# A change to a kernel

A Trainium2 kernel in raw Bass. Each change is traced through the code before it is run; then its result is given, and at the end why.

## The inputs

From the reference program:

~~~python
D_MODEL = 1024
BATCH = 1
SEQ = 512
DEPTH = 1
GDN_HEADS = 8
GDN_HEAD_DIM = 128
GDN_WIDTH = GDN_HEADS * GDN_HEAD_DIM
SSD_HEADS = 16
SSD_HEAD_DIM = 64
SSD_WIDTH = SSD_HEADS * SSD_HEAD_DIM
SSD_GROUPS = 2
SSD_STATE = 128
BC_WIDTH = SSD_GROUPS * SSD_STATE
MIX_WIDTH = GDN_WIDTH + SSD_WIDTH
CONV_K = 7
CHUNK = 64
N_EXPERTS = 16
EXPERT_FF = 512
EC_FACTOR = 2
EPS = 1e-6
DT_MIN = 1e-3
DT_MAX = 0.1
CONV_CH = 3 * GDN_WIDTH + SSD_WIDTH + 2 * BC_WIDTH
GATE_CH = GDN_WIDTH + SSD_WIDTH
SCALAR_CH = 4 * GDN_HEADS + 2 * SSD_HEADS
PROJ_OUT = CONV_CH + GATE_CH + SCALAR_CH
F32 = jnp.float32
DEPTH_2 = 2
HEAD_DIM = 64
MLA_HEADS = 6
MLA_NOPE = 64
MLA_ROPE = 32
MLA_V = 64
MLA_Q_LORA = 256
MLA_KV_LORA = 128
NSA_HEADS = 6
NSA_KV_HEADS = 2
NSA_GROUP = NSA_HEADS // NSA_KV_HEADS
NSA_BRANCHES = 3
CMP_LEN = 32
CMP_STRIDE = 16
CMP_HIDDEN = 128
SEL_LEN = 64
SEL_TOPK = 16
WINDOW = 512
SB_HEADS = 4
D_MIX = MLA_HEADS * MLA_V + NSA_HEADS * HEAD_DIM + SB_HEADS * HEAD_DIM
def setup_inputs(seed=0):
    out = dict(first_inputs(seed))
    for name, value in second_inputs(seed + 1).items():
        if name != "x":
            out[name + "_2"] = value
    return out
def setup_inputs(seed=0):
    import zlib
    import numpy as np
    out = dict(_drawn_inputs(seed))
    spreads = {}
    factors = {'conv_b': 3.464,
     'gdn_norm_w': 4.628,
     'ssd_D': 6.873,
     'ssd_norm_w': 3.528,
     'norm2_w': 3.378,
     'ffn1_norm_2': 4.707,
     'mix_norm_2': 4.656,
     'mla_q_norm_2': 8.0,
     'mla_kv_norm_2': 8.0,
     'nsa_gate_bias_2': 5.224,
     'nsa_cmp_pos_k_2': 8.0,
     'ffn2_norm_2': 5.405,
     'final_norm_2': 8.184,
     'nsa_cmp_pos_v_2': 4.308}
    for name, (base, spread) in spreads.items():
        noise = np.random.default_rng([zlib.crc32(name.encode()), seed]).standard_normal(out[name].shape)
        drawn = base * np.exp(spread * noise) if base else spread * noise
        out[name] = __import__('jax').numpy.asarray(drawn.astype(out[name].dtype))
    for name, factor in factors.items():
        out[name] = (out[name] * factor).astype(out[name].dtype)
    return out
~~~

## The kernel

This version passes the check below. Parts that the changes do not touch are left out, as marked.

~~~python
from contextlib import ExitStack, contextmanager
import concourse.bass as bass
import numpy as np
from concourse import mybir
F32 = mybir.dt.float32
F32R = mybir.dt.float32r
BF16 = mybir.dt.bfloat16
U8 = mybir.dt.uint8
ALU = mybir.AluOpType
ACT = mybir.ActivationFunctionType
AX = mybir.AxisListType.X
P = 128
T = 512
D = 1024
KD = D // P
NT = T // P
SLAB = 2048
SLOTS = 4
EPS = 1e-6
GH = 8
SH = 16
SG = 2
GK = 7
NG = GH + SH
NE = 16
EF = 512
CAP = 64
FF = 2816
FT = FF // P
LAYERS = 2
MASKED = -1e30
class Buffers:
    pass
class Sems:
    def __init__(self, handles):
        self.free = list(handles)
    def __call__(self, n=None):
        if n is None:
            return self.free.pop(0)
        return [self.free.pop(0) for _ in range(n)]
@contextmanager
def stage(nc, m, name):
    with nc.Block(name) as block:
        yield block, Sems(m.signals)
    nc.all_engine_barrier(sems_to_clear=range(m.signals[0].num, m.signals[-1].num + 1))
class Chain:
    def __init__(self, eng, sem):
        self.eng, self.sem, self.n = eng, sem, 0
    def __call__(self, ins):
        ins.then_inc(self.sem, 1)
        self.n += 1
        self.eng.wait_ge(self.sem, self.n)
def cut(buf, at, *shape):
    n = int(np.prod(shape))
    flat = buf[:, at:at + n]
    if len(shape) == 1:
        return flat
    names = "abcd"[:len(shape)]
    return flat.rearrange(f"p ({' '.join(names)}) -> p {' '.join(names)}", **dict(zip(names, shape)))
def tok(t):
    return slice(t * P, (t + 1) * P)
def slab_landed(pe, landed, i):
    pe.wait_ge(landed[i % SLOTS], 16 * (i // SLOTS + 1))
def product(pe, out, weights, moving, n=KD):
# ... lines 65 to 70 stand in the diff
def norm_stage(nc, m, name, src, gain, dst, tiles=KD, width=D):
    with stage(nc, m, name) as (block, sem):
        squared, summed, rooted, mean, chain = sem(5)
        sq = cut(m.norm_tmp, 0, 2, T)
        rstd = cut(m.norm_tmp, 2 * T, T)
        @block.scalar
        def _(act):
            for k in range(tiles):
                if k >= 2:
                    act.wait_ge(summed, k - 1)
                act.activation(sq[:, k % 2, :], src[:, k, :], ACT.Square).then_inc(squared, 1)
            act.wait_ge(mean, 1)
            act.activation(rstd, rstd, ACT.Sqrt).then_inc(rooted, 1)
        @block.tensor
        def _(pe):
            for k in range(tiles):
                pe.wait_ge(squared, k + 1)
                pe.matmul(m.ps[:, 0, :], m.ones, sq[:, k % 2, :], start=(k == 0),
                          stop=(k == tiles - 1)).then_inc(summed, 1)
        @block.vector
        def _(dve):
            dve.wait_ge(summed, tiles)
            dve.tensor_scalar(rstd, m.ps[:, 0, :], 1.0 / width, EPS, ALU.mult, ALU.add).then_inc(mean, 1)
            dve.wait_ge(rooted, 1)
            link = Chain(dve, chain)
            link(dve.reciprocal(rstd, rstd))
            for k in range(tiles):
                dve.scalar_tensor_tensor(dst[:, k, :], src[:, k, :], gain[:, k:k + 1], rstd,
                                         ALU.mult, ALU.mult)
def square_tiles(act, m, tmp, renewed, squared, folded):
    for k in range(KD):
        act.wait_ge(renewed, k + 1)
        if k >= 3:
            act.wait_ge(folded, k - 2)
        act.activation(m.squares if k == 0 else tmp[:, k % 2, :], m.resid[:, k, :], ACT.Square)\
            .then_inc(squared, 1)
def fold_squares(pool, m, tmp, squared, folded):
    for k in range(1, KD):
        pool.wait_ge(squared, k + 1)
        if k >= 2:
            pool.wait_ge(folded, k - 1)
        pool.tensor_tensor(m.squares, m.squares, tmp[:, k % 2, :], ALU.add).then_inc(folded, 1)
def resid_norm_stage(nc, m, name, gain, dst, renew=False):
    by_pool = () if renew else (2, 5, 7)
    by_dve = [k for k in range(KD) if k not in by_pool]
    with stage(nc, m, name) as (block, sem):
        gained, summed, mean, rooted, inverted, renewed, squared, folded = sem(8)
        rstd = cut(m.norm_tmp, 0, T)
        sq = cut(m.norm_tmp, 0, 2, T)
        @block.tensor
        def _(pe):
            pe.matmul(m.ps[:, 0, :], m.ones, m.squares, start=True, stop=True).then_inc(summed, 1)
        @block.scalar
        def _(act):
            for k in range(3):
# ... lines 126 to 153 left out
def ffn_stage(nc, m, name, gain, slabs, scale):
    with ExitStack() as ctx:
        def sb(what, *shape, dt=F32R):
            return ctx.enter_context(nc.sbuf_tensor(f"{name}_{what}", [P, *shape], dt))
# ... lines 158 to 165 left out
        with stage(nc, m, name) as (block, sem):
            landed, piece_in = sem(2), sem(pieces)
            hi_done, split, gated, used, scaled, taken, silued, multiplied, hid_hi_done, hidden = sem(10)
# ... lines 169 to 195 left out
            def _(act):
# ... lines 197 to 210 left out
                def up(n, q=None):
                    q = n if q is None else q
                    act.wait_ge(scaled, n + 1)
# ... lines 214 to 218 left out
                    w_part(ups + j + 2, j if q is None else q)
                ups_then_downs(act, up, down, lambda j: down(j, 0), downs - 2)
                square_tiles(act, m, gates, renewed, squared, folded)
            @block.vector
            def _(dve):
                def w_part(i, q):
                    dve.wait_ge(hi_done, i + pieces)
                    dve.tensor_tensor(w_lo[:, q, :], raw[:, q, :], w_hi[:, q, :].bitcast(F32), ALU.subtract)\
                        .then_inc(split, 1)
                dve.wait_ge(summed, 1)
                dve.tensor_scalar(rstd, m.ps[:, 7, :], 1.0 / D, EPS, ALU.mult, ALU.add).then_inc(mean, 1)
                for j in range(pieces):
                    dve.wait_ge(hi_done, j + 1)
                    dve.tensor_tensor(w_lo[:, 0, piece(j)], raw[:, 0, piece(j)],
                                      w_hi[:, 0, piece(j)].bitcast(F32), ALU.subtract).then_inc(split, 1)
                    for k in (2 * j, 2 * j + 1):
                        dve.wait_ge(x_hi_done, k + 1)
                        dve.scalar_tensor_tensor(x_lo[:, k, :], m.resid[:, k, :], gain[:, k:k + 1],
                                                 x_hi[:, k, :].bitcast(F32), ALU.mult, ALU.subtract)\
                            .then_inc(x_done, 1)
                w_part(1, 1)
                dve.wait_ge(rooted, 1)
                dve.reciprocal(rstd, rstd).then_inc(inverted, 1)
                dve.wait_ge(inverted, 1)
                def up(n, q=None):
                    q = n if q is None else q
                    dve.wait_ge(gated, n + 1)
                    dve.tensor_tensor(gates[:, q, :], m.ps[:, 2 * q, :], rstd, ALU.mult).then_inc(scaled, 1)
                    dve.wait_ge(used, n + 1)
                    if not isinstance(n, int) or n >= 1:
                        dve.wait_ge(hidden, n)
                    dve.tensor_tensor(lift, m.ps[:, 2 * q + 1, :], rstd, ALU.mult).then_inc(taken, 1)
                    w_part(n + 2, q)
                    dve.wait_ge(silued, n + 1)
                    dve.wait_ge(taken, n + 1)
                    dve.tensor_tensor(lift, lift, gates[:, q, :], ALU.mult)\
                        .then_inc(multiplied, 1)
                    dve.wait_ge(hid_hi_done, n + 1)
                    dve.tensor_tensor(hid_lo[:, n, :], lift, hid_hi[:, n, :].bitcast(F32),
                                      ALU.subtract).then_inc(hidden, 1)
                def down(j, q=None):
                    w_part(ups + j + 2, j if q is None else q)
                ups_then_downs(dve, up, down, lambda j: down(j, 0), downs - 2)
                for o in range(KD):
                    dve.wait_ge(banked, o + 1)
                    dve.scalar_tensor_tensor(m.resid[:, o, :], m.ps[:, o, :], scale, m.resid[:, o, :],
                                             ALU.mult, ALU.add).then_inc(renewed, 1)
            @block.gpsimd
            def _(pool):
                fold_squares(pool, m, gates, squared, folded)
            @block.tensor
            def _(pe):
                def parts(out, w, q, x, start, stop):
                    pairs = ((w_hi, x[0]), (w_hi, x[1]), (w_lo, x[0]))
                    for a, (wp, xp) in enumerate(pairs):
# ... lines 274 to 279 stand in the diff
                        at = k * 2 * P + part * P
                        return parts(m.ps[:, 2 * q + part, :], slice(at, at + P), q,
                                     (x_hi[:, k, :], x_lo[:, k, :]), k == 0, k == KD - 1)
                    if isinstance(n, int) and n == 0:
                        for k in range(KD):
                            pe.wait_ge(split, k // 2 + 1)
                            pe.wait_ge(x_done, k + 1)
                            for part, done in ((0, gated), (1, used)):
                                ins = one(k, part)
                                if k == KD - 1:
                                    ins.then_inc(done, 1)
                        return
                    pe.wait_ge(split, n + pieces)
                    if not isinstance(n, int) or n >= 2:
                        pe.wait_ge(taken, n - 1)
                    for part, done in ((0, gated), (1, used)):
                        for k in range(KD):
                            ins = one(k, part)
                        ins.then_inc(done, 1)
                def down(j, q=None, final=False):
                    q = j if q is None else q
                    first = isinstance(j, int) and j == 0
                    pe.wait_ge(split, ups + j + pieces)
                    pe.wait_ge(hidden, 2 * j + 2)
                    for o in (4, 5, 6, 7, 0, 1, 2, 3) if first else range(KD):
                        if first and o == 0:
                            pe.wait_ge(taken, ups)
                        for r in range(2):
                            k = 2 * j + r
                            ins = parts(m.ps[:, o, :], slice(r * D + o * P, r * D + (o + 1) * P), q % 2,
                                        (hid_hi[:, k, :], hid_lo[:, k, :]), first and r == 0, final and r == 1)
                        if final:
                            ins.then_inc(banked, 1)
                    if not final:
                        ins.then_inc(used, 1)
                ups_then_downs(pe, up, down, lambda j: down(j, 0, True))
def three_parts(pe, out, a, b, start, stop):
    pe.matmul(out, a[0], b[0], start=start, stop=False)
    pe.matmul(out, a[0], b[1], start=False, stop=False)
    return pe.matmul(out, a[1], b[0], start=False, stop=stop)
def down_stage(nc, m, name, slabs, first, src, tiles, scale):
    n_slabs = tiles // 2
    with ExitStack() as ctx:
        def sb(what, *shape):
            return ctx.enter_context(nc.sbuf_tensor(f"{name}_{what}", [P, *shape], F32R))
        w_hi, w_lo = sb("w_hi", 2, SLAB), sb("w_lo", 2, SLAB)
        s_hi, s_lo = sb("s_hi", 2, 2, T), sb("s_lo", 2, 2, T)
        with stage(nc, m, name) as (block, sem):
            landed = sem(SLOTS)
            hi_done, split, used, banked, renewed, squared, folded = sem(7)
            sq = cut(m.norm_tmp, 0, 2, T)
            @block.sync
            def _(sp):
                for i in range(n_slabs):
                    if i >= SLOTS:
                        sp.wait_ge(split, 2 * (i - SLOTS + 1))
                    sp.dma_start(m.ring[:, i % SLOTS, :], slabs[first + i]).then_inc(landed[i % SLOTS], 16)
            @block.scalar
            def _(act):
                for i in range(n_slabs):
                    q = i % 2
                    if i >= 2:
                        act.wait_ge(used, i - 1)
                    act.activation(s_hi[:, q, :, :], src[:, 2 * i:2 * i + 2, :], ACT.Copy).then_inc(hi_done, 1)
                    slab_landed(act, landed, i)
                    act.activation(w_hi[:, q, :], m.ring[:, i % SLOTS, :], ACT.Copy).then_inc(hi_done, 1)
                square_tiles(act, m, sq, renewed, squared, folded)
            @block.gpsimd
            def _(pool):
                fold_squares(pool, m, sq, squared, folded)
            @block.vector
            def _(dve):
                for i in range(n_slabs):
                    q = i % 2
                    dve.wait_ge(hi_done, 2 * i + 1)
                    dve.tensor_tensor(s_lo[:, q, :, :], src[:, 2 * i:2 * i + 2, :],
                                      s_hi[:, q, :, :].bitcast(F32), ALU.subtract).then_inc(split, 1)
                    dve.wait_ge(hi_done, 2 * i + 2)
                    dve.tensor_tensor(w_lo[:, q, :], m.ring[:, i % SLOTS, :], w_hi[:, q, :].bitcast(F32),
                                      ALU.subtract).then_inc(split, 1)
                for o in range(KD):
                    dve.wait_ge(banked, o + 1)
                    dve.scalar_tensor_tensor(m.resid[:, o, :], m.ps[:, o, :], scale, m.resid[:, o, :],
# ... lines 363 to 368 stand in the diff
                    for o in range(KD):
                        for r in range(2):
                            at = slice(r * D + o * P, r * D + (o + 1) * P)
                            ins = three_parts(pe, m.ps[:, o, :], (w_hi[:, q, at], w_lo[:, q, at]),
                                              (s_hi[:, q, r, :], s_lo[:, q, r, :]), i == 0 and r == 0,
                                              final and r == 1)
                        if final:
                            ins.then_inc(banked, 1)
                    if not final:
                        ins.then_inc(used, 1)
def constants():
    k, j = np.arange(P)[:, None], np.arange(P)[None, :]
    c = {
        "ident": k == j, "ones": np.ones((P, P)),
        "upto_f": k <= j, "after_f": k > j,
        "upto_b": k >= j, "after_b": k < j,
        "causal": np.where(j <= k, 0.0, MASKED),
    }
    pos = np.arange(T, dtype=np.float32)
    def rope(rot, starts, width):
        half = rot // 2
        turn = np.zeros((P, P), np.float32)
        cos, sin = np.ones((P, T), np.float32), np.zeros((P, T), np.float32)
        freq = np.float32(500000.0) ** (-np.arange(half, dtype=np.float32) / np.float32(half))
        ang = (pos[None, :] * freq[:, None]).astype(np.float32)
        for s in starts:
            for r in range(half):
                turn[s + half + r, s + r] = -1.0
                turn[s + r, s + half + r] = 1.0
            cos[s:s + half] = cos[s + half:s + rot] = np.cos(ang)
            sin[s:s + half] = sin[s + half:s + rot] = np.sin(ang)
        return turn, cos, sin
    c["turn_mla"], c["cos_mla"], c["sin_mla"] = rope(32, [64], 96)
    c["turn_nsa"], c["cos_nsa"], c["sin_nsa"] = rope(16, [0, 64], 128)
    q = np.arange(T)
    ncmp = T // 16 - 1
    end = np.arange(ncmp + 1) * 16 + 31
    cm = np.where(end[None, :] <= q[:, None], 0.0, MASKED).reshape(NT, P, ncmp + 1)
    c["cmp_mask"] = cm.transpose(1, 0, 2).reshape(P, -1)
    c["cmp_any"] = (q >= 31).astype(np.float32).reshape(NT, P).T
    c["slot"] = np.broadcast_to(np.arange(CAP), (P, CAP))
    lane = np.arange(P)
    side, direction = lane // 16 % 2, lane % 16 // 8
    c["lane"] = np.stack([(side == s) & (direction == d) for d in range(2) for s in range(2)], 1)
    levels = []
    for b in (1, 2, 4, 8, 16, 32, 64):
        low = (k // (2 * b) == j // (2 * b)) & (k % (2 * b) >= b) & (j % (2 * b) < b)
        levels.append((low, low.T))
    bytes_ = np.concatenate([mask for pair in levels for mask in pair], 1).astype(np.float32)
    return {n: np.ascontiguousarray(v, np.float32) for n, v in c.items()}, bytes_
def scalars_stage(nc, m, io):
    s = m.scal
    raw = cut(m.work, 0, NT, 4 * GH + 2 * SH)
    w = cut(m.work, 256, KD, 4 * GH + 2 * SH)
    bias, a_log = cut(m.work, 768, 64), cut(m.work, 832, 48)
# ... lines 424 to 426 left out
    with stage(nc, m, "scalars") as (block, sem):
# ... lines 428 to 434 left out
        def _(pe):
# ... lines 436 to 440 left out
            for t in range(NT):
# ... lines 442 to 444 left out
                ins = pe.matmul(m.ps[:, 5, t * 48:t * 48 + 48], m.ones, flat["g"][:, t, :], start=True,
# ... lines 446 to 541 left out
def gdn_heads(nc, m, io):
# ... lines 543 to 558 left out
    both = [o[:, hh, :, :].rearrange("p t i -> p (t i)") for hh in range(2)]
    back = [o[:, 2 + hh, :, :].rearrange("p t i -> p (t i)") for hh in range(2)]
    chains = [(d, hh) for d in range(2) for hh in range(2)]
    upto, after = (m.upto_f, m.upto_b), (m.after_f, m.after_b)
# ... lines 563 to 574 left out
    with stage(nc, m, "gdn") as (block, sem):
# ... lines 576 to 608 left out
        def _(pe):
# ... lines 610 to 618 left out
            def lengths(p):
# ... lines 620 to 623 left out
                for n in range(4):
                    pe.wait_ge(squared, 4 * p + n + 1)
                    pe.matmul(m.ps[:, 4 + n, :], m.ones, flat(sq[:, n, :, :]), start=True, stop=True)\
                        .then_inc(summed, 1)
            def out(q):
                pe.wait_ge(dec_done, min(4 * q + 8, 4 * pairs))
                for hh in range(2):
                    pe.wait_ge(o_squared, 2 * q + hh + 1)
                    pe.matmul(m.ps[:, 6 + hh, :], m.ones, back[hh], start=True, stop=True).then_inc(o_summed, 1)
# ... lines 633 to 696 left out
            def tokens(p):
# ... lines 698 to 703 left out
                for i, (d, hh) in enumerate(chains):
                    pe.wait_ge(laid_g, 4 * p + i + 1)
                    pe.matmul(m.ps[:, 2 * i, :], m.ones, flat(gu[:, i, :, :]), start=True, stop=True)\
# ... lines 707 to 709 left out
                for i in range(4):
                    pe.wait_ge(laid_b, 4 * p + i + 1)
                    pe.wait_ge(decayed, 8 * p + i + 1)
                    pe.matmul(m.ps[:, i, :], m.ones, flat(kb[:, i, :, :]), start=True, stop=True)\
# ... lines 714 to 975 left out
def ssd_group(nc, m, io, g):
# ... lines 977 to 979 left out
    def piece(*shape):
        p = cut(w, at[0], *shape)
        at[0] += int(np.prod(shape))
# ... lines 983 to 991 left out
    upto, after = (m.upto_f, m.upto_b), (m.after_f, m.after_b)
# ... lines 993 to 1052 left out
    with stage(nc, m, "ssd_heads") as (block, sem):
# ... lines 1054 to 1064 left out
        def _(pe):
            for j in range(5):
                for n in range(4 * j, 4 * j + 4) if j < 4 else ():
# ... lines 1068 to 1072 left out
                    pe.matmul(m.ps[:, 2 * (n % 2), :], m.ones, flat, start=True, stop=True).then_inc(decays, 1)
# ... lines 1074 to 1125 left out
    with stage(nc, m, "ssd_norm") as (block, sem):
# ... lines 1127 to 1136 left out
        def _(pe):
            for i in range(4):
                pe.wait_ge(squared, i + 1)
                ins = pe.matmul(m.ps[:, 0, :], m.ones, sq[:, i, :], start=(i == 0), stop=(i == 3))
# ... lines 1141 to 1395 left out
C_Q, C_KV, K_PE, N_Q, N_KC, N_KS, N_KW, N_VC, S_Q, S_K, TILES2 = 0, 2, 3, 4, 7, 8, 9, 10, 11, 13, 15
V_SEL, V_WIN, V_SB = 0, 2 * HD, 4 * HD
@contextmanager
def mixer2_memory(nc, m):
    with ExitStack() as ctx:
        def sb(what, *shape):
            return ctx.enter_context(nc.sbuf_tensor(f"mix2_{what}", [P, *shape], F32))
        b = Buffers()
        b.col = m.col
        m.ring = sb("ring", SLOTS, SLAB)
        m.norm_tmp = sb("norm_tmp", 3 * T)
        b.projected = sb("projected", TILES2 * T)
        b.f = cut(b.projected, 0, TILES2, T)
        b.v = sb("values", NT, T)[:, :, :]
        b.gates = sb("gates", NT, GATES)[:, :, :]
        yield b
@contextmanager
def heads_memory(nc, m, b):
    with nc.sbuf_tensor("mix2_probs", [P, 8192], F32) as o, \
            nc.sbuf_tensor("mix2_work", [P, 10752], F32) as w:
        b.swapped = cut(w, 0, 2, T)
        b.stats = cut(w, 2048, 8, 4)
        b.kc, b.vc = cut(w, 2080, 2, 32), cut(w, 2144, 2, HD)
        b.hidden, b.tmp = cut(w, 2272, 4 * NCMP), cut(w, 2400, 4 * NCMP)
        b.q, b.k, b.v_mla = cut(w, 2560, MLA_H, T), cut(w, 5632, MLA_H, T), cut(w, 8704, NT, MLA_H * HD)
        b.sb = [[cut(w, at, NT, T) for at in (2560, 4608, 6656)],
                [cut(b.projected, 0, NT, T), cut(b.projected, 2048, NT, T), cut(w, 8704, NT, T)]]
        b.prob = cut(o, 0, 2, 2, 10 * P)
        b.prob_t = cut(m.ring[:, :, :].rearrange("p s n -> p (s n)"), 0, 2, 2, 10 * P)
        b.cmp_prob, b.cmp_t = cut(o, 5120, NSA_H * NT, NCMP), cut(o, 5888, 2, T)
        b.cmp_stats = cut(o, 6912, 2, NSA_H * NT)
        b.blocks = cut(o, 4096, 2, CMP_LEN, 2 * NCMP)
        b.turn_tmp = cut(o, 6144, 2, T)
        yield
LAYER_COLS = (("ffn1", KD), ("mix", KD), ("ffn2", KD), ("q_norm", 2), ("kv_norm", 1), ("pos_k", CMP_LEN),
              ("pos_v", CMP_LEN), ("w2_k", HD), ("w2_v", HD))
LAYER_WIDTH = sum(w for _, w in LAYER_COLS)
def tile_scale(n):
    return HD ** -0.5 if N_Q <= n < N_KC else 1.0
def project2(nc, m, b, slabs):
    n_slabs = 10
    x = m.ring[:, 2:4, :].rearrange("p s n -> p (s n)").rearrange("p (k t) -> p k t", k=KD)
    with ExitStack() as ctx:
        def sb(what, *shape):
            return ctx.enter_context(nc.sbuf_tensor(f"project_{what}", [P, *shape], F32R))
        x_hi, x_lo = sb("x_hi", KD, T), sb("x_lo", KD, T)
        w_hi, w_lo = sb("w_hi", 2, SLAB), sb("w_lo", 2, SLAB)
        with stage(nc, m, "mix_project") as (block, sem):
            landed = sem(2)
            x_hi_done, x_done, hi_done, split, projected, read_v, read_a = sem(7)
            @block.sync
            def _(sp):
                for i in range(n_slabs):
                    if i >= 2:
                        sp.wait_ge(split, i - 1)
# ... lines 1451 to 1456 stand in the diff
                    return w_hi[:, i % 2, lo:lo + width], w_lo[:, i % 2, lo:lo + width]
                for n in range(TILES2 + 1):
                    i, at = n // 2, n % 2 * P
                    pe.wait_ge(split, i + 1)
                    if n >= 4:
                        pe.wait_ge(read_a if n % 2 else read_v, (n - 4) // 2 + 1)
                    if n < TILES2:
                        for k in range(KD):
                            if n == 0:
                                pe.wait_ge(x_done, k + 1)
                            ins = three_parts(pe, m.ps[:, n % 4, :], ws(i, k, at), xs(k), k == 0, k == KD - 1)
                    else:
                        for t in range(NT):
                            for k in range(KD):
                                ins = three_parts(pe, m.ps[:, 3, t * GATES:(t + 1) * GATES], xs(k, tok(t)),
                                                  ws(i, k, at, GATES), k == 0, k == KD - 1)
                    ins.then_inc(projected, 1)
                for i in (8, 9):
                    pe.wait_ge(split, i + 1)
                    for t in range(NT):
                        for k in range(4):
                            ins = three_parts(pe, m.ps[:, 4 + t, :], xs(4 * (i - 8) + k, tok(t)),
                                              ws(i, k, 0, T, 4), i == 8 and k == 0, i == 9 and k == 3)
                        if i == 9:
                            ins.then_inc(projected, 1)
            @block.scalar
            def _(act):
                def hi_part(i):
                    act.wait_ge(landed[i % 2], 16 * (i // 2 + 1))
                    if i >= 2:
                        act.wait_ge(projected, 2 * (i - 1))
                    act.activation(w_hi[:, i % 2, :], m.ring[:, i % 2, :], ACT.Copy).then_inc(hi_done, 1)
                hi_part(0)
                for k in range(KD):
                    act.activation(x_hi[:, k, :], x[:, k, :], ACT.Copy).then_inc(x_hi_done, 1)
                hi_part(1)
                for i in range(n_slabs - 2):
                    n = 2 * i + 1
                    if n < TILES2:
                        act.wait_ge(projected, n + 1)
                        act.activation(b.f[:, n, :], m.ps[:, n % 4, :], ACT.Copy, scale=tile_scale(n)).then_inc(read_a, 1)
                    hi_part(i + 2)
                act.wait_ge(read_v, 9)
                act.activation(b.gates, b.gates, ACT.Sigmoid)
                for t in (1, 3):
                    act.wait_ge(projected, TILES2 + 2 + t)
                    act.activation(b.v[:, t, :], m.ps[:, 4 + t, :], ACT.Copy)
            @block.vector
            def _(dve):
                def lo_part(i):
                    dve.wait_ge(hi_done, i + 1)
                    dve.tensor_tensor(w_lo[:, i % 2, :], m.ring[:, i % 2, :], w_hi[:, i % 2, :].bitcast(F32),
                                      ALU.subtract).then_inc(split, 1)
                lo_part(0)
                for k in range(KD):
# ... lines 1512 to 1528 left out
def rope_stage(nc, m, name, tiles, tmp, after=None):
    with stage(nc, m, name) as (block, sem):
        turned, read, scaled, chain, done, swapped = sem(6)
        @block.tensor
        def _(pe):
            for n, (x, turn, _, _) in enumerate(tiles):
                if n >= 4:
                    pe.wait_ge(read, n - 3)
                rows = x.shape[0]
# ... lines 1538 to 1540 left out
        def _(pool):
            for n, (x, _, cos, _) in enumerate(tiles):
                pool.wait_ge(turned, n + 1)
                pool.tensor_tensor(x, x, cos[0:x.shape[0]], ALU.mult).then_inc(scaled, 1)
        @block.vector
        def _(dve):
            for n, (x, _, _, sin) in enumerate(tiles):
                rows = x.shape[0]
# ... lines 1549 to 1552 left out
                dve.wait_ge(scaled, n + 1)
# ... lines 1554 to 1674 left out
def attention(nc, m, b, dst):
# ... lines 1676 to 1698 left out
    with stage(nc, m, "attention") as (block, sem):
        scored, maxed, exped, scaled, turned, copied, summed, read = sem(8)
        cmp_scored, cmp_masked, cmp_shifted, cmp_exped, cmp_ready, chain = sem(6)
        @block.tensor
        def _(pe):
# ... lines 1704 to 1716 left out
            def fill(w, e, a):
# ... lines 1718 to 1723 left out
                for t, items in FILLS[a]:
                    for i in sorted(items):
                        pe.wait_ge(scaled, tile_of(w, LAST_FIRST.index(i), e) + 1)
# ... lines 1727 to 1734 left out
                pe.wait_ge(copied, fills - 2)
                pe.wait_ge(cmp_ready, h % 2 + 1)
                for i in range(NT):
                    ins = pe.transpose(m.ps[0:NCMP, fill_bank(fills), tok(i)],
                                       b.cmp_prob[:, (h % 2 * half + h // 2) * NT + i, :], m.ident)
                ins.then_inc(turned, 1)
                fills += 1
            def combine(w):
                pair, kind = place(w), pairs[w][0][0]
                first = kind != "win"
                out = [m.ps[e * HD:(e + 1) * HD, 6, :] for e in range(2)]
                v = [operands(*unit)[2] for unit in pairs[w]]
                if first and pair:
                    pe.wait_ge(read, pair)
                if w == 0:
                    pe.wait_ge(cmp_masked, 1)
                pe.wait_ge(copied, fills)
                if kind == "sel":
                    for e, (_, h) in enumerate(pairs[w]):
                        pe.matmul(out[e], b.vc[0:NCMP, h // 3, :], b.cmp_t[0:NCMP, e, :], start=True, stop=False)
                    first = False
                for a, t, off in ((2, 0, 0), (1, 1, 0), (0, 2, P), (0, 3, 0)):
                    at = fill_at[a] + off
                    for e in range(2):
                        ins = pe.matmul(out[e][:, keys_of(t)], v[e](t),
                                        b.prob_t[:, w % 2, e, at:at + T - t * P],
                                        start=first and t == 0, stop=t == 3 and kind != "sel")
                ins.then_inc(summed, 1)
            for w in range(n_pairs + 1):
                old, new = w > 0, w < n_pairs
                if old:
                    fill(w - 1, 0, 0)
                    fill(w - 1, 1, 0)
                if new:
                    score(w, 0)
                    score(w, 1)
                if old:
                    fill(w - 1, 0, 1)
                    fill(w - 1, 1, 1)
                if new:
                    score(w, 2)
                if old:
                    fill(w - 1, 0, 2)
                    fill(w - 1, 1, 2)
                    if is_cmp(w - 1):
                        for _, h in pairs[w - 1]:
                            fill_compressed(h)
                if new:
                    score(w, 3)
                if not old:
                    for part in range(2):
                        for h in range(part, NSA_H, 2):
                            rows = slice(h % 2 * HD, h % 2 * HD + HD)
                            for i in range(NT):
                                at = (h // 2 * NT + i) * NCMP
# ... lines 1790 to 1795 stand in the diff
        def _(act):
            fills = 0
            def copy(w, e, a):
                nonlocal fills
                act.wait_ge(turned, fills + 1)
                if w >= 2:
                    act.wait_ge(summed, w - 1)
                act.activation(b.prob_t[:, w % 2, e, fill_at[a]:fill_at[a] + fill_width[a]],
                               m.ps[:, fill_bank(fills), 0:fill_width[a]], ACT.Copy).then_inc(copied, 1)
                fills += 1
            def copy_compressed(h):
                nonlocal fills
                act.wait_ge(turned, fills + 1)
                act.activation(b.cmp_t[0:NCMP, h % 2, :], m.ps[0:NCMP, fill_bank(fills), :], ACT.Copy)\
                    .then_inc(copied, 1)
                fills += 1
            def exp(w, idx):
                i = LAST_FIRST[idx]
                for e in range(2):
                    n, width = tile_of(w, idx, e), (i + 1) * P
                    act.wait_ge(maxed, n + 1)
                    if w >= 2:
                        act.wait_ge(turned, fills_before(w - 1))
                    act.activation(b.prob[:, w % 2, e, prob_at[i]:prob_at[i] + width],
                                   m.ps[:, bank_of(idx, e), 0:width], ACT.Exp, bias=b.stats[:, n % 8, 0:1],
                                   accum_out=b.stats[:, n % 8, 1:2]).then_inc(exped, 1)
            for w in range(n_pairs + 1):
                old, new = w > 0, w < n_pairs
                if old:
                    copy(w - 1, 0, 0)
                    copy(w - 1, 1, 0)
                if new:
                    exp(w, 0)
                if old:
                    copy(w - 1, 0, 1)
                    copy(w - 1, 1, 1)
                if new:
                    exp(w, 1)
                if old:
                    copy(w - 1, 0, 2)
                    copy(w - 1, 1, 2)
                    if is_cmp(w - 1):
                        for _, h in pairs[w - 1]:
                            copy_compressed(h)
                if new:
                    exp(w, 2)
                    exp(w, 3)
                if w in (1, 2):
                    act.wait_ge(cmp_shifted, w)
                    part = b.cmp_prob[:, (w - 1) * half * NT:w * half * NT, :]
                    act.activation(part, part, ACT.Exp).then_inc(cmp_exped, 1)
        @block.vector
        def _(dve):
            steps = 0
            def marked(ins):
# ... lines 1851 to 1863 left out
            def normalize(n, inverted_at):
# ... lines 1865 to 1874 left out
                ins.then_inc(scaled, 1)
# ... lines 1876 to 1887 left out
                dve.wait_ge(chain, masked_at)
                dve.tensor_reduce(peak, p, AX, ALU.max).then_inc(cmp_masked, 1)
                dve.wait_ge(cmp_masked, part + 1)
                dve.tensor_tensor(p, p, peak.unsqueeze(2).to_broadcast([P, rows, NCMP]), ALU.subtract)\
                    .then_inc(cmp_shifted, 1)
            def compressed_scale(part):
                rows = half * NT
                p = b.cmp_prob[:, part * rows:(part + 1) * rows, :]
                total = b.cmp_stats[:, 1, part * rows:(part + 1) * rows]
                dve.wait_ge(cmp_exped, part + 1)
                at = marked(dve.tensor_reduce(total, p, AX, ALU.add))
                dve.wait_ge(chain, at)
                at = marked(dve.reciprocal(total, total))
                dve.wait_ge(chain, at)
                gate = b.gates.rearrange("p t (j s n) -> p s j t n", s=2, n=3)[:, part, :, :, 0]
                at = marked(dve.tensor_tensor(total.rearrange("p (h t) -> p h t", t=NT),
                                              total.rearrange("p (h t) -> p h t", t=NT), gate, ALU.mult))
                dve.wait_ge(chain, at)
                dve.tensor_tensor(p, p, total.unsqueeze(2).to_broadcast([P, rows, NCMP]), ALU.mult)\
                    .then_inc(cmp_ready, 1)
            def store(w):
                dve.wait_ge(summed, w + 1)
                dve.tensor_copy(dst[:, place(w), :], m.ps[:, 6, :]).then_inc(read, 1)
            gates = b.gates.rearrange("p t (h n) -> p t h n", n=3)[:, :, :, 0]
            marked(dve.tensor_tensor(gates, gates, m.cmp_any.unsqueeze(2).to_broadcast([P, NT, NSA_H]), ALU.mult))
            for n in range(8 * n_pairs + lag):
                if n >= lag:
                    normalize(n - lag, invert(n - lag))
                if n < 8 * n_pairs:
                    reduce(n)
                if n in (7, 9):
                    compressed(n // 9)
                if n in (19, 27):
                    compressed_scale((n - 19) // 8)
                w = n // 8 - 2
                if n % 8 == 3 and w >= 0 and not is_cmp(w):
                    store(w)
            store(n_pairs - 1)
def stick_breaking(nc, m, b, pair, dst):
    scale = HD ** -0.5
    strict = m.after_b
    units = [(e, t) for e in range(2) for t in range(NT)]
    n_units = len(units)
    span = lambda t: slice(t * P, T)
    def piece(i, e, t):
        return b.sb[e][i][:, t, span(t)]
    soft = lambda e, t: piece(0, e, t)
    beta = lambda e, t: piece(1, e, t)
    rem = lambda e, t: piece(2, e, t)
    bank = lambda e, t: m.ps[:, NT * e + t, span(t)]
    with stage(nc, m, f"sticks_{pair}") as (block, sem):
        scored, absed, logged, rem_done, suffixed, added, exped, masked, summed, chain, scaled, mins = sem(12)
        @block.tensor
        def _(pe):
            for e, t in units:
# ... lines 1943 to 1948 stand in the diff
                    ins = pe.matmul(bank(e, t), m.after_f, rem(e, t), start=True, stop=(t == NT - 1))
                    for later in range(t + 1, NT):
                        ins = pe.matmul(m.ps[:, NT * e + t, span(later)], m.ones, rem(e, later), start=False,
                                        stop=(later == NT - 1))
                    ins.then_inc(suffixed, 1)
            for e in range(2):
                h = 2 * pair + e
                pe.wait_ge(masked, NT * (e + 1))
                for t in range(NT):
                    ins = pe.matmul(m.ps[e * HD:(e + 1) * HD, 0, span(t)],
                                    b.v[:, t, V_SB + h * HD:V_SB + (h + 1) * HD], beta(e, t), start=(t == 0),
                                    stop=(t == NT - 1))
            ins.then_inc(summed, 1)
        @block.scalar
        def _(act):
            for n, (e, t) in enumerate(units):
                act.wait_ge(scored, n + 1)
                act.activation(rem(e, t), bank(e, t), ACT.Copy, scale=scale).then_inc(scaled, 1)
            for n, (e, t) in enumerate(units):
                act.wait_ge(scaled, n + 1)
                act.activation(soft(e, t), rem(e, t), ACT.Abs).then_inc(absed, 1)
            for n, (e, t) in enumerate(units):
                act.wait_ge(absed, n + 1)
                act.activation(soft(e, t), soft(e, t), ACT.Exp, scale=-1.0).then_inc(absed, 1)
            for n, (e, t) in enumerate(units):
                act.wait_ge(absed, n_units + n + 1)
                act.activation(soft(e, t), soft(e, t), ACT.Ln, bias=1.0).then_inc(logged, 1)
            for n, (e, t) in enumerate(units):
                act.wait_ge(added, n + 1)
                act.activation(beta(e, t), beta(e, t), ACT.Exp).then_inc(exped, 1)
        @block.vector
        def _(dve):
            link = Chain(dve, chain)
            for n, (e, t) in enumerate(units):
                dve.wait_ge(scaled, n + 1)
                dve.tensor_scalar(beta(e, t), rem(e, t), 0.0, None, ALU.min).then_inc(mins, 1)
            for n, (e, t) in enumerate(units):
                dve.wait_ge(logged, n + 1)
                dve.wait_ge(mins, n + 1)
                link(dve.tensor_tensor(beta(e, t), beta(e, t), soft(e, t), ALU.subtract))
                link(dve.tensor_tensor(rem(e, t), beta(e, t), rem(e, t), ALU.subtract))
                own = b.sb[e][2][:, t, tok(t)]
                dve.tensor_tensor(own, own, strict, ALU.mult).then_inc(rem_done, 1)
            for n, (e, t) in enumerate(units):
                dve.wait_ge(suffixed, n + 1)
                dve.tensor_tensor(beta(e, t), beta(e, t), bank(e, t), ALU.add).then_inc(added, 1)
            for n, (e, t) in enumerate(units):
                dve.wait_ge(exped, n + 1)
                own = b.sb[e][1][:, t, tok(t)]
                dve.tensor_tensor(own, own, strict, ALU.mult).then_inc(masked, 1)
            dve.wait_ge(summed, 1)
            dve.tensor_copy(dst[:, (MLA_H + NSA_H) // 2 + pair, :], m.ps[:, 0, :])
def mixer2(nc, m, io, l):
    slabs = io["w_mix2"][l]
    with mixer2_memory(nc, m) as b:
# ... lines 2004 to 2006 left out
        with nc.sbuf_tensor("mix2_turned", [P, KD, T], F32) as turned:
# ... lines 2008 to 2036 left out
def memory(nc, ctx):
    m = Buffers()
    def sb(name, *shape, dt=F32):
        return ctx.enter_context(nc.sbuf_tensor(name + "_sb", [P, *shape], dt))
    m.signals = [ctx.enter_context(nc.semaphore(f"signal_{i}")) for i in range(48)]
    m.ps = ctx.enter_context(nc.psum_tensor("psum", [P, 8, T], F32))
    m.resid = sb("resid", KD, T)
    m.squares = sb("squares", T)[:, :]
    floats, _ = constants()
    m.const = sb("const", sum(v.shape[1] for v in floats.values()))
    at = 0
    view = {}
    for n, v in floats.items():
        view[n] = m.const[:, at:at + v.shape[1]]
        at += v.shape[1]
    m.ident, m.ones, m.causal = view["ident"], view["ones"], view["causal"]
# ... lines 2053 to 2071 left out
def mixer_memory(nc, m, name, first=False):
    with ExitStack() as ctx:
        def sb(what, *shape, dt=F32):
            return ctx.enter_context(nc.sbuf_tensor(f"{name}_{what}", [P, *shape], dt))
# ... lines 2076 to 2105 left out
def column_slabs(w, width=256):
    n = w.shape[1] // width
    k = w.shape[0] // P
    return np.ascontiguousarray(w.reshape(k, P, n, width).transpose(2, 1, 0, 3).reshape(n, P, k * width))
def row_slabs(w, rows=2):
    n = w.shape[0] // (rows * P)
    return np.ascontiguousarray(w.reshape(n, rows, P, w.shape[1]).transpose(0, 2, 1, 3).reshape(n, P, -1))
# ... lines 2113 to 2147 left out
def expert_slabs(gate, up, down):
    e = gate.shape[0]
# ... lines 2150 to 2161 left out
    both = np.stack([gate.reshape(k, P, FT, P), up.reshape(k, P, FT, P)], 3)
# ... lines 2163 to 2199 left out
def start_stage(nc, m, io):
    x = cut(m.work, 0, NT, D)
    mask_in = cut(m.work, NT * D, m.masks.shape[1])
    with stage(nc, m, "start") as (block, sem):
# ... lines 2204 to 2206 left out
        def _(sp):
            sp.dma_start(m.const[:, :], io["const_f"]).then_inc(const_in, 16)
# ... lines 2209 to 2287 left out
def kernel(**inputs):
# ... lines 2289 to 2292 left out
    io = {n: nc.dram_tensor(n, v.shape, mybir.dt.from_np(v.dtype), kind="ExternalInput").ap()
# ... lines 2294 to 2298 left out
~~~

## The check

Each version is built for the chip and then run in the instruction-level simulator with its race detector on. The run must end, and the outputs must be finite and agree with the reference within bounds. A version can fail by a data race, a semaphore race, a deadlock, NaN or inf, wrong values, a read of memory that it has not written, or a refusal by the build. The simulator fills memory that was never written with NaN and refuses most reads of bytes that still belong to an earlier tile.

## Change 1, to the kernel above

~~~diff
--- before.py
+++ after.py
@@ -65,6 +65,9 @@
     for k in range(n):
         ins = pe.matmul(out, weights(k), moving(k), start=(k == 0), stop=(k == n - 1))
     return ins
+def keep_running(pe, m, out, n):
+    for _ in range(n):
+        pe.matmul(out, m.ones, m.const[:, 0:out.shape[1]], start=True, stop=True)
 def columns(m, i, half, width=P):
     w = m.ring[:, i % SLOTS, :].rearrange("p (k n) -> p k n", k=KD)
     return lambda k: w[:, k, half * P:half * P + width]
@@ -274,6 +277,7 @@
                         ins = pe.matmul(out, wp[:, q, w], xp, start=start and a == 0, stop=stop and a == 2)
                     return ins
                 pe.matmul(m.ps[:, 7, :], m.ones, m.squares, start=True, stop=True).then_inc(summed, 1)
+                keep_running(pe, m, m.ps[:, 6, :], 2)
                 def up(n, q=None):
                     q = n if q is None else q
                     def one(k, part):
@@ -363,6 +367,7 @@
                                              ALU.mult, ALU.add).then_inc(renewed, 1)
             @block.tensor
             def _(pe):
+                keep_running(pe, m, m.ps[:, 7, :], 7)
                 for i in range(n_slabs):
                     q, final = i % 2, i == n_slabs - 1
                     pe.wait_ge(split, 2 * i + 2)
@@ -1451,6 +1456,7 @@
                     sp.dma_start(m.ring[:, i % 2, :], slabs[i]).then_inc(landed[i % 2], 16)
             @block.tensor
             def _(pe):
+                keep_running(pe, m, m.ps[:, 7, :], 3)
                 xs = lambda k, at=slice(0, T): (x_hi[:, k, at], x_lo[:, k, at])
                 def ws(i, k, at, width=P, n=KD):
                     lo = k * (SLAB // n) + at
@@ -1790,6 +1796,7 @@
                                 ins = pe.matmul(m.ps[:, 6 + part, at:at + NCMP], b.f[rows, N_Q + h // 2, tok(i)],
                                                 b.kc[rows, h // 3, 0:NCMP], start=True, stop=True)
                         ins.then_inc(cmp_scored, 1)
+                    keep_running(pe, m, m.ps[:, 5, :], 4)
                 if old:
                     combine(w - 1)
         @block.scalar
@@ -1943,6 +1950,7 @@
                 rows = slice(e * HD, (e + 1) * HD)
                 q, k = b.f[rows, S_Q + pair, span(t)], b.f[rows, S_K + pair, tok(t)]
                 pe.matmul(bank(e, t), k, q, start=True, stop=True).then_inc(scored, 1)
+            keep_running(pe, m, m.ps[:, NT - 1, 0:(NT - 1) * P], 14)
             for e in range(2):
                 pe.wait_ge(rem_done, NT * (e + 1))
                 for t in range(NT):
~~~

### Trace

1. Hunks in order.
- H1: new `keep_running`: n matmuls of `m.ones` by `m.const[:, 0:out.shape[1]]` into `out`, start and stop set, no semaphore.
- H2: `ffn_stage`, PE: 2 into bank 6, after the `summed` matmul into bank 7.
- H3: `down_stage`, PE: 7 into bank 7 at stage start.
- H4: `project2`, PE: 3 into bank 7 at stage start.
- H5: `attention`, PE: 4 into bank 5 at w=0, after the `cmp_scored` matmuls.
- H6: `stick_breaking`, PE: 14 into `m.ps[:, 3, 0:384]`, after the score matmuls, before the `rem_done` wait.

2. H1 operands. `m.const` is fp32 SBUF and starts with ident, ones, upto_f, after_f: 4 × 128 = 512 finite columns. `sp.dma_start(m.const[:, :], io["const_f"])` in the start stage writes it, and the passing version already reads `m.ones` from the same load. `m.ones` is [128,128], the moving operand [128,512] or [128,384], the output at most one bank. Legal and written before use.

3. H2. Can another engine be in bank 6? DVE reads `m.ps[:, 7, :]` after `summed`, a different bank. `up` uses banks 2q and 2q+1; the PE split `w_hi[:, q, ...]` and `pe.wait_ge(taken, n - 1)` point to q in {0,1}, banks 0 to 3, though `ups_then_downs` is left out. Bank 6 is next written in `down(0)` with `first and r == 0` as start, which overwrites. The DVE read of bank 6 follows `dve.wait_ge(banked, o + 1)`, incremented by later matmuls. The Trainium skill, TensorE page, states that matmuls start and complete in program order. Closed.

4. H3. Bank 7 is rewritten at i=0, o=7, r=0 with `i == 0 and r == 0` as start. Its only reader waits `banked` ≥ 8, after the last slab. The all-engine barrier that ends `stage` orders the previous stage's reads. No overlap.

5. H4. Tiles n=0..14 use banks n % 4, the gates bank 3. Bank 7 is `4 + t` at t=3, opened at `i == 8 and k == 0`. ACT reads it after `act.wait_ge(projected, TILES2 + 2 + t)` = 20, the last increment (16 + 4). The dummy data is gone by then.

6. H5. Does bank 5 hold scores at w=0? Banks 6 and 7 take the compressed scores and bank 6 the output of `combine`. Scores go to `bank_of(idx, e)` and transposes to `fill_bank(fills)`; both definitions, and some of `fill`'s waits, are left out. At w=0 `old` is false, so no fill has been issued and `copy` waits `turned` ≥ 1, which comes from later PE work. If bank 5 is a fill bank the dummy writes are ordered; if a score bank, they overlap `exp`. The printed lines do not decide this.

7. H6, addresses. `bank(e, t)` = `m.ps[:, 4e + t, t*128:512]`. Units n=0..7 map to banks 0..7. Unit n=3 (e=0, t=3) is bank 3, columns 384:512, bytes 1536 to 2047. The dummy target is bank 3, columns 0:384, bytes 0 to 1535, all 128 partitions. Disjoint columns, the same bank and all four quadrants.

8. H6, readers. ACT runs `act.wait_ge(scored, n + 1)` then `act.activation(rem(e, t), bank(e, t), ACT.Copy, scale=scale).then_inc(scaled, 1)`. At n=3 it reads bank 3 once `scored` ≥ 4. PE issues the 8 score matmuls with no wait in the printed lines, then the 14 dummy matmuls. Does anything hold them until `scaled` ≥ 4? `keep_running` has no wait, and `pe.wait_ge(rem_done, NT * (e + 1))` stands after it. Does anything hold the ACT read until they finish? They increment nothing, and ACT needs only `scored` ≥ 4. The two are unordered.

9. H6, timing and rule. ACT first copies units 0, 1, 2 (512, 384, 256 columns) while PE has only units 4 to 7 left, after which 14 matmuls of 384 columns occupy bank 3 for microseconds. The read of unit 3 may fall inside that window, and it is unordered on any schedule. The Trainium skill, PSUM page, states that a TensorE write and a ScalarE read in one bank and quadrant collide even at disjoint columns, and that guarding goes by bank, not by address. Before the change PE returned to bank 3 only after `rem_done` ≥ 4, which follows `scaled` ≥ 4 through `mins` and `logged`. The change adds a bank conflict.

10. H6, values. A start matmul clears bits, not data, so columns 384:512 keep the score. The suffix matmul into `bank(0, 3)` has `start=True`, and for t=3 no `later` matmul follows. Columns 0:384 of bank 3 are never read. Apart from the collision, values stay right.

11. Weighing. H1 to H4 close on start flags and existing waits. H5 rests on unseen lines and comes earlier if it fails, also as a PSUM race. H6 shows in printed lines a PE write to bank 3 with nothing ordering it against ACT's read of the same bank. The forecast is a data race, a PSUM bank conflict in the first `sticks` stage; a pass would need a detector that compares bytes only.

Verdict before the run: it fails with a data race (chance of passing: 22 in 100).

### Result

The version failed with a data race.

~~~text
PsumBankConflict: PSUM bank conflict (core 0): Activation READ(psum) and the earlier PE WRITE(psum) both use PSUM bank 3, partitions 0-31, and nothing orders them: the earlier instruction is PE instruction #5724 and engine Activation is only synchronized with PE instructions through #5711.
Prior Instruction I-11362 :  PE Matmult out=[dt.float32@psum_set+1536:[[4096, 128], [1, 384]]] in=[dt.float32@const_sb_set:[[3400, 128], [1, 384]], dt.float32@const_sb_set+128:[[3400, 128], [1, 128]]] start_tensor_calc=True stop_tensor_calc=True tile_size=(128, 128) tile_position=(0, 0) 
Current Instruction I-11409 : ACT Activation wait:S[signal_0]>=4 out=[dt.float32@mix2_work_set+8576:[[10752, 128], [1, 128]]] in=[dt.float32@psum_set+1920:[[4096, 128], [1, 128]], 0, 0.125, 0] func=ActivationFunctionType.Copy  update:S[signal_10]++1
~~~

## Trying a fix

Steps 7 to 9 found it: PE #5724 at `psum_set+1536` (bank 3, 384 columns) is the `keep_running` matmul; the read at 1920 behind `signal_0>=4` is unit 3's copy, synchronized only through #5711. The dummies must wait for that copy's `scaled`, count 4.

~~~diff
--- before.py
+++ after.py
@@ -1951,4 +1951,5 @@
                 q, k = b.f[rows, S_Q + pair, span(t)], b.f[rows, S_K + pair, tok(t)]
                 pe.matmul(bank(e, t), k, q, start=True, stop=True).then_inc(scored, 1)
+            pe.wait_ge(scaled, NT)
             keep_running(pe, m, m.ps[:, NT - 1, 0:(NT - 1) * P], 14)
             for e in range(2):
~~~

`scaled` reaches 4 when ACT has copied units 0 to 3, so bank 3 is released. Its next reader, DVE, waits for `suffixed`, from later PE work. No cycle arises: those copies need only `scored`, issued before the wait. All increments of `scaled` come from ACT in order. `b.sb` reuses projected tiles that attention reads, so attention's dummies likely already passed. The remaining risk is a fault in a later stage. Chance of passing: 92 in 100.

The patched version passed the check.

The run confirms that `pe.wait_ge(scaled, NT)` ends the conflict. The attention fillers and every later stage pass in the simulator too; no run on a chip is shown. That attention runs before `stick_breaking` was inferred in the try, since the calls are left out. The patch cures the fault and keeps all 14 matmuls. It gives up the overlap of these fillers with the first four ACT copies. The fillers of the other hunks passed together, none tested alone.

## Why change 1 failed

The rule that decides the case is in the Trainium skill's PSUM page: a TensorE write and a ScalarE read are kept apart by bank and quadrant, not by address. Before the change, `pe.wait_ge(rem_done, NT * (e + 1))` kept PE out of bank 3 until the copy was done. By that page, an overlap on a chip raises a collision error (status 1004) and can corrupt the read.

The trace in hindsight. Steps 7 to 9 decided it. Step 3 inferred q in {0,1} with `ups_then_downs` left out, and step 6 rested on the unprinted `bank_of` and `fill_bank`. The patched version differs only in `stick_breaking`, so the bank 6 and bank 5 fillers stand in it and the simulator accepts them; the role of bank 5 stays unshown. Step 11's doubt about a detector that compares bytes only is settled: the message compares banks. Its "first `sticks` stage" is likely, but the message does not name the stage.

To carry over. When filler matmuls are aimed at unused columns of a PSUM bank, list every ScalarE or VectorE access still pending in that bank and quadrant. Each one must be ordered against the fillers, since disjoint columns do not separate them.
